# A change to a kernel

A Trainium2 kernel in raw Bass. Each change is traced through the code before it is run; then its result is given, and at the end why.

## The inputs

From the reference program:

~~~python
D_MODEL = 2048
BATCH = 1
SEQ = 256
DEPTH = 1
CONF_WIDTH = D_MODEL // 2
CONF_KERNEL = 31
SCONV_WIDTH = D_MODEL // 2
SCONV_KERNEL = 3
HEAD_DIM = 64
N_Q_HEADS = (D_MODEL // 2) // HEAD_DIM
N_KV_HEADS = 4
Q_WIDTH = N_Q_HEADS * HEAD_DIM
KV_WIDTH = N_KV_HEADS * HEAD_DIM
WINDOW = 128
BLOCK = 128
N_BRANCH = 3
D_FF = 4 * D_MODEL
RMS_EPS = 1e-6
LN_EPS = 1e-5
IN_SPLITS = (CONF_WIDTH, CONF_WIDTH,
             SCONV_WIDTH, SCONV_WIDTH, SCONV_WIDTH,
             Q_WIDTH, KV_WIDTH, KV_WIDTH,
             N_BRANCH * D_MODEL)
IN_WIDTH = sum(IN_SPLITS)
kernel_name = "hybrid_conformer_shortconv_swa_sink_block"
_drawn_inputs = setup_inputs
def setup_inputs(seed: int = 0) -> dict:
    key = jax.random.key(seed)
    ks = jax.random.split(key, 20)
    f32 = jnp.float32
    def nrm(k, shape, scale):
        return jax.random.normal(k, shape, f32) * scale
    return {
        "x": nrm(ks[0], (BATCH, SEQ, D_MODEL), 1.0),
        "norm_mix_g": 1.0 + nrm(ks[1], (DEPTH, D_MODEL), 0.02),
        "w_in": nrm(ks[2], (DEPTH, D_MODEL, IN_WIDTH), D_MODEL ** -0.5),
        "gate_b": nrm(ks[3], (DEPTH, N_BRANCH, D_MODEL), 0.02),
        "conf_dw": nrm(ks[4], (DEPTH, CONF_KERNEL, CONF_WIDTH), CONF_KERNEL ** -0.5),
        "conf_ln_g": 1.0 + nrm(ks[5], (DEPTH, CONF_WIDTH), 0.02),
        "conf_ln_b": nrm(ks[6], (DEPTH, CONF_WIDTH), 0.02),
        "w_conf_out": nrm(ks[7], (DEPTH, CONF_WIDTH, D_MODEL), CONF_WIDTH ** -0.5),
        "sconv_w": nrm(ks[8], (DEPTH, SCONV_KERNEL, SCONV_WIDTH), SCONV_KERNEL ** -0.5),
        "w_sconv_out": nrm(ks[9], (DEPTH, SCONV_WIDTH, D_MODEL), SCONV_WIDTH ** -0.5),
        "sinks": nrm(ks[10], (DEPTH, N_Q_HEADS), 0.5),
        "w_attn_out": nrm(ks[11], (DEPTH, Q_WIDTH, D_MODEL), Q_WIDTH ** -0.5),
        "w_mix_out": nrm(ks[12], (DEPTH, D_MODEL, D_MODEL), D_MODEL ** -0.5),
        "norm_ffn_g": 1.0 + nrm(ks[13], (DEPTH, D_MODEL), 0.02),
        "w_up": nrm(ks[14], (DEPTH, D_MODEL, D_FF), D_MODEL ** -0.5),
        "w_down": nrm(ks[15], (DEPTH, D_FF, D_MODEL), D_FF ** -0.5),
        "final_g": 1.0 + nrm(ks[16], (D_MODEL,), 0.02),
    }
def setup_inputs(seed=0):
    import zlib
    import numpy as np
    out = dict(_drawn_inputs(seed))
    spreads = {}
    factors = {'norm_mix_g': 2.852,
     'gate_b': 8.0,
     'conf_ln_g': 60.392,
     'conf_ln_b': 64.0,
     'sinks': 64.0,
     'norm_ffn_g': 11.644,
     'final_g': 8.469}
    for name, (base, spread) in spreads.items():
        noise = np.random.default_rng([zlib.crc32(name.encode()), seed]).standard_normal(out[name].shape)
        drawn = base * np.exp(spread * noise) if base else spread * noise
        out[name] = __import__('jax').numpy.asarray(drawn.astype(out[name].dtype))
    for name, factor in factors.items():
        out[name] = (out[name] * factor).astype(out[name].dtype)
    return out
~~~

## The kernel

This version passes the check below. Parts that the changes do not touch are left out, as marked.

~~~python
import concourse.bass as bass
from concourse import mybir
from contextlib import ExitStack
F32 = mybir.dt.float32
F32R = mybir.dt.float32r
ACT = mybir.ActivationFunctionType
ALU = mybir.AluOpType
AX = mybir.AxisListType
P = 128
D = 2048
SEQ = 256
FF = 4 * D
NT = D // P
W2 = D // 2
HT = W2 // P
TAPS = 31
TAPS3 = 3
HD = 64
HEADS = W2 // HD
KVH = 4
KVW = KVH * HD
BLK = 128
# ... lines 23 to 26 left out
COLS = 256
KT = 4
ROWS = KT * P
RING = 4
LOOKAHEAD = 3
KFULL = D // ROWS
DCOLS = 512
DKT = KT * COLS // DCOLS
DROWS = DKT * P
KDOWN = D // DROWS
NBLK = D // DCOLS
C_AVAL, C_AGATE = 0, W2
C_B, C_C, C_BH = 2 * W2, 3 * W2, 4 * W2
C_Q, C_K, C_V = 5 * W2, 6 * W2, 6 * W2 + KVW
C_G = 6 * W2 + 2 * KVW
# ... lines 42 to 47 left out
        self.slabs = []
        for n, size in enumerate(groups):
# ... lines 50 to 60 left out
        ph = phases[name] = Phase(name, trips, groups, s, g)
        s, g = s + trips * ph.nslabs, g + trips * ph.ngroups
    for name, trips, groups in (("up", 4, [KFULL] * 2), ("down", NBLK // 2, [KDOWN] * 2)):
        ph = phases[name] = Phase(name, trips, groups, s, g)
        s, g = s + trips * ph.nslabs, g + trips * ph.ngroups
    return phases
PH = plan()
# ... lines 68 to 71 left out
CHUNK_SLABS = sum(PH[name].trips * PH[name].nslabs for name in ("up", "down"))
CHUNK_GROUPS = sum(PH[name].trips * PH[name].ngroups for name in ("up", "down"))
TOTAL = PH["up"].slab0 + CHUNKS * CHUNK_SLABS
# ... lines 75 to 77 left out
T1, T3, T2, T4 = range(4)
S1, S2, S3, S4 = range(4)
P_SUMS = 5
MIX_QUADS, GATE_QUADS = 3, 6
# ... lines 82 to 88 stand in the diff
        return ph.slabs
    return [(n, i, KDOWN) for n, i in PAIR + PAIR_ENDS[last_trip(ph, c, t)]]
def quads(ph, c, t):
    if ph.name == "A" or ph.name == "mix" and t == 0:
# ... lines 93 to 108 left out
    if ph.name in ("mix", "down") and t:
# ... lines 110 to 121 left out
FORMS_LO = {("C", 3, 11): 0, ("A", 0, 2): 1, ("A", 0, 9): 2, ("A", 1, 19): 3, ("mix", 0, 1): 4, ("mix", 0, 4): 5}
H_SUMS = {("C", 3, 9): 0, ("A", 0, 0): 1, ("A", 0, 7): 2}
MIX_AT = (4, 6, 10)
MIX_SQ = (5, 6, 7, 15)
# ... lines 126 to 133 stand in the diff
            body(PH[name], c, t)
    body(PH["glu"], 0, 0)
    loop("glu", first=1)
    loop("short")
    body(PH["kv"], 0, 0)
    for t in range(PH["q"].trips):
        body(PH["q"], 0, t)
# ... lines 141 to 157 left out
def slab_of(ph, c, t, k):
    return ph.slab0 + k + t * ph.nslabs + c * CHUNK_SLABS
def group_of(ph, c, t, n):
    return ph.group0 + n + t * ph.ngroups + c * CHUNK_GROUPS
def copies(ph, c, t, n):
    return group_of(ph, 0, t, n) + 1 if ph.name != "up" else PH["B"].group0 + n + (t + c * ph.trips) * ph.ngroups + 1
def build(nc, x, norm_mix_g, w_in, gate_b, conf_dw, conf_ln_g, conf_ln_b, w_conf_out, sconv_w,
          w_sconv_out, sinks, w_attn_out, w_mix_out, norm_ffn_g, w_up, w_down, final_g, out):
    w_in, w_conf_out, w_sconv_out = w_in[0], w_conf_out[0], w_sconv_out[0]
    w_attn_out, w_mix_out, w_up, w_down = w_attn_out[0], w_mix_out[0], w_up[0], w_down[0]
    ctx = ExitStack()
    with ctx:
        def sb(name, shape, dt=F32):
            return ctx.enter_context(nc.sbuf_tensor(name, shape, dt))
        def sem(name):
            return ctx.enter_context(nc.semaphore(name))
        w_raw = sb("w_raw", [P, RING, KT, COLS])
        w_hi = sb("w_hi", [P, RING, KT, COLS], F32R)
        w_lo = sb("w_lo", [P, RING, KT, COLS], F32R)
        y_tok = sb("y_tok", [P, 2, D])
        h_hl = sb("h_hl", [P, NT, 2, SEQ], F32R)
        z_ba = sb("z_ba", [P, HT, 2, SEQ], F32R)
        merged = sb("merged", [P, NT, SEQ])
        PADL = TAPS - 1
        GLU_AT = HT * 2 * SEQ
# ... lines 183 to 185 left out
        def view(name, whole, offset, shape, dt=F32):
            return nc.alloc_sbuf_tensor_at(name, shape, dt, offset=nc.lookup_mloc(whole).addr + 4 * offset)
        z_c = view("z_c", region, 0, [P, HT, 2, SEQ], F32R)
        glu = view("glu", region, GLU_AT, [P, HT, PADL + SEQ])
# ... lines 190 to 196 left out
        x_square2 = view("x_square2", merged, W2, [P, W2])
# ... lines 198 to 201 left out
        a_forms = view("a_forms", z_ba, 0, [P, 4, 2, 4, P], F32R)
        merged_tok = view("merged_tok", merged, 0, [P, 2, D])
        square = view("square", z_ba, D, [P, DCOLS])
        q_t = sb("q_t", [P, HT, SEQ])
        w_sums = view("w_sums", q_t, 0, [P, 4, DCOLS])
        k_dup = sb("k_dup", [P, KVH, SEQ])
        v_tok = sb("v_tok", [P, 2, KVW])
        pair = [sb(f"pair{i}", [P, 2, SEQ]) for i in range(3)]
        wide_gate = sb("wide_gate", [P, 2, DCOLS])
# ... lines 211 to 216 stand in the diff
        q_now = sb("q_now", [P, 2, SEQ])
        k_now = sb("k_now", [P, 1, SEQ])
        v_now = sb("v_now", [P, 2, HD])
        assert [nc.lookup_mloc(b).addr - nc.lookup_mloc(probs).addr for b in (probs_t, q_now, k_now)] == [6144, 9216, 11264]
        mix_forms = view("mix_forms", probs, 0, [P, MIX_QUADS, 2, 4, P], F32R)
        h_forms = view("h_forms", probs, 0, [P, H_FORMS, 2, 4, P], F32R)
        gate_forms = view("gate_forms", region, GLU_AT, [P, 2, 4, DCOLS], F32R)
        gates_x = view("gates_x", wide_gate, 0, [P, 2, DCOLS])
        gates_y = view("gates_y", k_dup, 0, [P, 2, DCOLS])
# ... lines 226 to 231 left out
        stat = sb("stat", [P, SEQ])
        par = sb("par", [P, 512])
        sinkb = sb("sinkb", [P, HEADS])
        top = sb("top", [P, 2, 2, 2])
        neg_top = sb("neg_top", [P, 2, 2, 2])
        sink_d = sb("sink_d", [P, 2, 2, 2])
        sink_e = sb("sink_e", [P, 2, 2, 2])
        denom = sb("denom", [P, 2, 2, 2])
        rdenom = sb("rdenom", [P, 2, 2, 2])
# ... lines 241 to 248 stand in the diff
        hi_done, lo_done, slab_used = sem("hi_done"), sem("lo_done"), sem("slab_used")
        half_copied, half_sum, evac_done = sem("half_copied"), sem("half_sum"), sem("evac_done")
        zeroed, consts, par_t, par_ok = sem("zeroed"), sem("consts"), sem("par_t"), sem("par_ok")
        warm, rows_g_in, rows_in = sem("warm"), sem("rows_g_in"), sem("rows_in")
        x_in = [sem(f"x_in{i}") for i in range(5)]
        x_t, x_hi, h_lo, x_sq, x_sq2 = sem("x_t"), sem("x_hi"), sem("h_lo"), sem("x_sq"), sem("x_sq2")
        sum1, var1, root1, inv1, diag1, stat1, rstd1 = (sem(n) for n in (
            "sum1", "var1", "root1", "inv1", "diag1", "stat1", "rstd1"))
        glu_sig, glu_done, gated_done, short_step, z_b_f, z_b_hi, z_b_lo = (sem(n) for n in (
            "glu_sig", "glu_done", "gated_done", "short_step", "z_b_f", "z_b_hi", "z_b_lo"))
        conv_a, conv_b, conv_c = sem("conv_a"), sem("conv_b"), sem("conv_c")
        k_in, v_t, v_copied = sem("k_in"), sem("v_t"), sem("v_copied")
        q_ready, v_ready, s_ready, masked, top_step, exp_done, norm_step, t_ready, t_copied, o_ready, o_step = (
            sem(n) for n in ("q_ready", "v_ready", "s_ready", "masked", "top_step", "exp_done", "norm_step",
                             "t_ready", "t_copied", "o_ready", "o_step"))
        ln_v, ln_pe, ln_act = sem("ln_v"), sem("ln_pe"), sem("ln_act")
        bias_in, gate_sig, m_sum, m_t, m_hi, m_lo, m_f = (sem(n) for n in (
            "bias_in", "gate_sig", "m_sum", "m_t", "m_hi", "m_lo", "m_f"))
        g_bias, g_add, h_f = sem("g_bias"), sem("g_add"), sem("h_f")
        r_t, r_hi, r_sq, r_lo = sem("r_t"), sem("r_hi"), sem("r_sq"), sem("r_lo")
        sum2, var2, root2, inv2, diag2, stat2, rstd2 = (sem(n) for n in (
            "sum2", "var2", "root2", "inv2", "diag2", "stat2", "rstd2"))
        hid_f, hid_hi, hid_lo = sem("hid_f"), sem("hid_hi"), sem("hid_lo")
        f_one, f_raw, f_hi, f_lo = sem("f_one"), sem("f_raw"), sem("f_hi"), sem("f_lo")
        t_raw, t_two, t_hi, t_lo = sem("t_raw"), sem("t_two"), sem("t_hi"), sem("t_lo")
        c_full, p_one, p_sum, p_last = sem("c_full"), sem("p_one"), sem("p_sum"), sem("p_last")
        gf_in, y_sq, y_gain = sem("gf_in"), sem("y_sq"), sem("y_gain")
# ... lines 276 to 281 stand in the diff
            return t2[:, None, :].to_broadcast((P, 2, SEQ))
        def both512(row):
            return row[:, None, :].to_broadcast((P, 2, DCOLS))
# ... lines 285 to 291 stand in the diff
            return acc[:, tile // 2 % 4, tile % 2 * SEQ:(tile % 2 + 1) * SEQ]
        def bank(ph, n):
            if ph.name in ("A", "mix", "up", "down"):
                return 4 + 2 * (n % 2)
# ... lines 296 to 304 left out
        def _(sp):
            def load_x(i):
                cols = slice(*X_PARTS[i])
                sp.dma_start(y_tok[:, :, cols], x[0][:, cols].rearrange("(b p) n -> p b n", p=P)).then_inc(x_in[i], 16)
            def load_slab(ph, c, t, k):
                n, i, _ = order_of(ph, c, t)[k]
                s = slab_of(ph, c, t, k)
                if ph.name in ("B", "C", "A"):
                    b = BRANCH[ph.name]
                    col = (2 * t + n % 2 if ph.name == "A" else t) * DCOLS
                    if n > (ph.name == "A"):
                        w = (w_conf_out, w_sconv_out, w_attn_out)[b]
                    else:
                        w, col = w_in, col + (C_G + b * D)
                    row = i * DROWS
                else:
# ... lines 321 to 325 left out
                    col = t * step + starts[n]
                    row = i * (DROWS if ph.name in ("mix", "down") else ROWS)
                    if ph.name == "up":
                        col = c * D + col
                    if ph.name == "down":
                        row = c * D + row
                shared = ph.name == "B"
                if not (isinstance(s, int) and s < RING or shared and k == KDOWN):
                    sp.wait_ge(lo_done, s + (shared and k == KDOWN - 1) - (RING - 1))
                if ph.name in TOKEN_ROWS:
                    sp.dma_start(wide_rows(w_raw[:, k % RING]), w[bass.ds(row, DROWS), bass.ds(col, DCOLS)]
                                 .rearrange("(a p) n -> p a n", p=P)).then_inc(raw_full[k % RING], 16)
# ... lines 338 to 350 stand in the diff
                        sp.wait_ge(evac_done, PH["kv"].group0 + 1)
                        for half in range(2):
                            for odd in range(2):
                                sp.dma_start(k_dup[half * HD:(half + 1) * HD, odd:KVH:2, :],
                                             pair[0][odd * HD:(odd + 1) * HD, :, :]).then_inc(k_in, 16)
                    load_slab(ph, c, t, k)
                    if ph.name in ("B", "C") and k == 4:
                        load_bias(ph, t, bias_row)
# ... lines 359 to 361 left out
                    if ph.name == "down" and isinstance(c, int) and c == CHUNKS - 1 and t == 0 and k == 8:
                        sp.wait_ge(slab_used, slab_of(ph, c, 0, 0))
# ... lines 364 to 367 left out
            def rows(dst, src, done):
                sp.dma_start(dst, src).then_inc(done, 16)
            def load_rows():
                rows(rows_a[:, :], norm_ffn_g[0].rearrange("(t p) -> t p", p=P), rows_in)
                rows(rows_b[0:8, :], conf_ln_g[0].rearrange("(t p) -> t p", p=P), rows_in)
                rows(rows_b[8:16, :], conf_ln_b[0].rearrange("(t p) -> t p", p=P), rows_in)
                rows(rows_b[16:40, :], sconv_w[0].rearrange("k (t p) -> (k t) p", p=P), rows_in)
                for part in (slice(0, 16), slice(16, TAPS)):
                    rows(dw_rows[part, :], conf_dw[0][part, :], rows_in)
# ... lines 377 to 383 stand in the diff
                sp.wait_ge(scaled[i], 1)
                sp.dma_start(out[0][b * P:(b + 1) * P, cols], yg_tok[:, b, cols]).then_inc(stored, 16)
            sp.wait_ge(stored, 64)
        @block.gpsimd
        def _(pool):
# ... lines 389 to 401 left out
        def _(act):
            def hi(ph, c, t, k):
# ... lines 404 to 407 left out
                act.wait_ge(raw_full[ahead % RING], raw_count(ph, c, t, ahead))
                if not (isinstance(s, int) and s == 0):
                    act.wait_ge(slab_used, s)
                q = ahead % RING
                if ahead - 1 in quads(ph, c, t):
                    act.activation(half_rows(w_hi[:, q], 1), half_rows(w_raw[:, q], 1), ACT.Copy).then_inc(hi_done, 1)
                else:
                    act.activation(w_hi[:, q], w_raw[:, q], ACT.Copy).then_inc(hi_done, 1)
            def forms_hi(ph, c, t, k):
# ... lines 417 to 419 left out
                if k + 1 in quads(ph, c, t):
                    act.activation(forms_of(ph)[:, 0, 0:2, :], w_sums[:, 0:2, :], ACT.Copy).then_inc(t_hi, 1)
            def first_product(ph, c, t, k):
# ... lines 423 to 427 left out
                act.wait_ge(slab_used, slab_of(ph, c, t, k))
                act.activation((gate_part if ph.name == "A" else p_part)[:, :], acc[:, P_BANK["P1"], :], ACT.Copy).then_inc(p_one, 1)
            def y_squared(b, j, count):
                if count:
                    act.wait_ge(y_sq, count)
                act.activation(y_square[:, :], y_tok[:, b, j * DCOLS:(j + 1) * DCOLS], ACT.Square,
                               accum_out=part_sq[:, 1, b, j:j + 1]).then_inc(y_sq, 1)
# ... lines 435 to 441 left out
            def start_pair(i):
                act.wait_ge(x_t, i + 1)
                for e in range(2):
                    tile = 2 * i + e
                    act.activation(h_hl[:, tile, 0, :], x_turned(i)[:, e * SEQ:(e + 1) * SEQ], ACT.Copy,
                                   scale=par[:, PR_G1 + tile:PR_G1 + tile + 1]).then_inc(x_hi, 1)
            def x_squares(m):
                b, cols = m % 2, slice(m // 2 * W2, (m // 2 + 1) * W2)
                if m:
                    act.wait_ge(x_sq, m)
                for i in ((0, 1, 2), (3, 4))[m // 2]:
# ... lines 453 to 468 stand in the diff
                    act.wait_ge(done, g + 1)
                    act.activation(wide_gate[:, b, :], wide_gate[:, b, :], ACT.Sigmoid).then_inc(gate_sig, 1)
            def exps(t, p, e):
                act.wait_ge(top_step, t * 10 + 5 * p + 5)
                for b, cols in ((0, slice(0, BLK)), (1, slice(BLK, SC))):
# ... lines 474 to 478 left out
            def copy_t(t, p):
# ... lines 480 to 482 left out
                for e in range(2):
                    act.activation(probs_t[:, e, :], aux[2 + e][:, 0:SC], ACT.Copy).then_inc(t_copied, 1)
            def ln_square(i):
                act.wait_ge(ln_v, 6 + i)
                act.activation(glu[:, 4 * i:4 * i + 4, 0:SEQ], conv[:, 4 * i:4 * i + 4, :], ACT.Square).then_inc(ln_act, 1)
# ... lines 488 to 495 left out
            def ln_hi(i):
                act.wait_ge(ln_v, 25 + 4 * i)
                act.activation(z_ba[:, 4 * i:4 * i + 4, 0, :], conv[:, 4 * i:4 * i + 4, :], ACT.Copy).then_inc(ln_act, 1)
# ... lines 499 to 523 left out
            def forms_hi_of(made):
                act.wait_ge(f_raw, 2 * made + 2)
                act.activation((h_forms, mix_forms)[made // 3][:, made % 3, 0, :, :].rearrange("p f n -> p (f n)"),
                               pair[2][:, :, :].rearrange("p e n -> p (e n)"), ACT.Copy).then_inc(f_hi, 1)
# ... lines 528 to 534 left out
            def trip(ph, c, t):
                if ph == "v tokens":
                    return
                for k in range(ph.nslabs):
# ... lines 539 to 544 left out
                    n, i, size = order_of(ph, c, t)[k]
                    ends = i == size - 1
                    g = group_of(ph, c, t, n)
                    if ph.name == "B":
                        if k == 0:
                            act.wait_ge(evac_done, PH["q"].group0 + 4)
                            act.activation(q_now[:, :, :], q_t[:, bass.ds(t * 2, 2), :], ACT.Copy,
                                           scale=float(HD) ** -0.5).then_inc(q_ready, 1)
                            act.wait_ge(k_in, 64)
                            act.activation(k_now[:, :, :], k_dup[:, bass.ds(t, 1), :], ACT.Copy).then_inc(q_ready, 1)
                        for p in range(2):
                            if k == AT["copy"][p]:
                                copy_t(t, p)
# ... lines 558 to 567 stand in the diff
                        act.wait_ge(slab_used, slab_of(ph, c, t, k) + 1)
                        if not (isinstance(g, int) and g == 0):
                            act.wait_ge(half_sum, g)
                        b = bank(ph, n)
                        act.activation(second[:, :, :], acc[:, b:b + 2, SEQ:], ACT.Copy).then_inc(half_copied, 1)
                    if ph.name == "glu":
                        if ends and n == 1:
                            act.wait_ge(evac_done, g + 1)
                            act.activation(gate[:, :, :], pair[1][:, :, :], ACT.Sigmoid).then_inc(glu_sig, 1)
                    if ph.name == "short" and ends and n == 2:
                        act.wait_ge(z_b_f, t + 1)
                        act.activation(z_ba[:, bass.ds(t * 2, 2), 0, :], pair[2][:, :, :], ACT.Copy).then_inc(z_b_hi, 1)
# ... lines 580 to 629 left out
        def _(dve):
# ... lines 631 to 659 left out
            def forms_lo(ph, c, t, k, part):
                dve.wait_ge(t_hi, quad_of(ph, c, t, k) * 2 + part + 1)
                two = slice(2, 4) if part == 0 else slice(0, 2)
                dve.tensor_tensor(forms_of(ph)[:, 1, two, :], w_sums[:, two, :], forms_of(ph)[:, 0, two, :].bitcast(F32),
                                  ALU.subtract).then_inc(t_lo, 1)
            def token_sums(ph, c, t):
                base = P_SUMS * pair_of(ph, c, t)
                g = group_of(ph, c, t, 0)
                last = last_trip(ph, c, t)
# ... lines 669 to 722 left out
            def gate_sums(t, step):
# ... lines 724 to 742 left out
                if step:
                    n = step - 1
                    g, row = ((gates_x, bias_row), (gates_y, bias_y))[n]
# ... lines 746 to 753 left out
            def merge(t, n):
                j = 2 * t + n
                cols, g = slice(j * DCOLS, (j + 1) * DCOLS), PH["A"].group0 + 4 * t + 2 + n
                dve.wait_ge(slab_used, slab_of(PH["A"], 0, t, 19 + 4 * n) + 1)
                for b, done, count in ((0, half_sum, 2), (1, evac_done, 1)):
# ... lines 759 to 761 left out
                    dve.tensor_tensor(product[:, :], acc[:, 4 + 2 * n + b, :], (gates_x, gates_y)[n][:, b, :],
                                      ALU.mult).then_inc(done, count)
                    dve.wait_ge(done, PH["A"].group0 + 4 * t + 2 + 2 * n if not b else g + 1)
                    dve.tensor_tensor(m, m, product[:, :], ALU.add).then_inc(m_sum, 1)
            def gains(j):
                cols = slice(j * DCOLS, (j + 1) * DCOLS)
# ... lines 768 to 776 stand in the diff
                    tile = 2 * i + e
                    dve.scalar_tensor_tensor(h_hl[:, tile, 1, :], x_turned(i)[:, e * SEQ:(e + 1) * SEQ],
                                             par[:, PR_G1 + tile:PR_G1 + tile + 1], h_hl[:, tile, 0, :].bitcast(F32),
                                             ALU.mult, ALU.subtract).then_inc(h_lo, 1)
# ... lines 781 to 790 stand in the diff
                dve.tensor_copy(par[:, 0:PR_A], aux[3][:, 0:PR_A]).then_inc(par_ok, 1)
                dve.tensor_copy(par[:, PR_LNG:PR_LNG + PR_B], aux[3][:, PR_LNG:PR_LNG + PR_B]).then_inc(par_ok, 1)
                dve.tensor_copy(par[:, PR_DW:PR_DW + HT * TAPS], aux[3][:, PR_DW:PR_DW + HT * TAPS]).then_inc(par_ok, 1)
                dve.memset(glu[:, :, 0:PADL], 0.0).then_inc(par_ok, 1)
            def spread_diagonal(done):
                for b in range(2):
                    dve.tensor_scalar(stat[:, b * P:(b + 1) * P], ident[:, :], mix_stat[:, 3, b:b + 1], None,
                                      ALU.mult).then_inc(done, 1)
            def mean_eps(dst, src, scale, eps, done):
                dve.tensor_scalar(dst, src, scale, eps, ALU.mult, ALU.add).then_inc(done, 1)
            def tap(tile, k, step, at):
# ... lines 802 to 804 left out
                if k == 0:
                    dve.tensor_scalar(dst, src, w, None, ALU.mult).then_inc(step, 1)
                else:
                    if at is not None:
                        dve.wait_ge(step, at)
                    dve.scalar_tensor_tensor(dst, src, w, dst, ALU.mult, ALU.add).then_inc(step, 1)
            def top_of(t, p):
                dve.wait_ge(s_ready, t * 2 + p + 1)
                for e in range(2):
                    dve.tensor_tensor(probs[:, p, e, :], aux[e][:, 0:SC], mask[:, :], ALU.add).then_inc(masked, 1)
                dve.wait_ge(masked, t * 4 + 2 * p + 2)
                dve.reduce_max(top[:, p, :, 0], probs[:, p, :, 0:BLK], AX.X).then_inc(top_step, 1)
                dve.reduce_max(top[:, p, :, 1], probs[:, p, :, BLK:SC], AX.X).then_inc(top_step, 1)
# ... lines 818 to 821 left out
                dve.tensor_scalar(neg_top[:, p], top[:, p], -1.0, None, ALU.mult).then_inc(top_step, 1)
                dve.tensor_tensor(sink_d[:, p], sink, top[:, p], ALU.subtract).then_inc(top_step, 1)
# ... lines 824 to 913 left out
            def final_block(c, t):
# ... lines 915 to 936 left out
                def scale(b, half):
                    part = slice(half * W2, (half + 1) * W2)
                    dve.tensor_scalar(yg_tok[:, b, part], yg_tok[:, b, part], tok_stat[:, 2, b:b + 1], None,
                                      ALU.mult).then_inc(scaled[2 * b + half], 1)
                dve.wait_ge(p_sum, P_SUMS * (pair_of(PH["down"], c, t) + 1))
# ... lines 942 to 958 left out
            def trip(ph, c, t):
                if ph == "v tokens":
                    dve.wait_ge(v_t, 1)
                    dve.tensor_copy(v_tok[:, :, :].rearrange("p b n -> p (b n)"), aux[2][:, :]).then_inc(v_copied, 1)
                    return
                for k in range(ph.nslabs):
                    if ph.name == "B":
                        for p in range(2):
                            if k == AT["norm"][p]:
                                normalise(t, p)
                        if k == 0:
                            dve.wait_ge(v_copied, 1)
# ... lines 971 to 977 stand in the diff
                        spread_diagonal(diag1)
                    if k + 3 in quads(ph, c, t):
                        forms_second(ph, c, t, k + 3)
                    if k == 15 and paired(ph, c, t) and ph.name != "A":
# ... lines 982 to 991 left out
                    n, i, size = order_of(ph, c, t)[k]
                    s, g, ends = slab_of(ph, c, t, k), group_of(ph, c, t, n), i == size - 1
                    if ph.name == "down" and not last_trip(ph, c, t):
                        continue
                    if last_trip(ph, c, t):
                        if k == 8:
                            token_sums(ph, c, t)
                        if k in (9, 10):
                            dve.wait_ge(p_sum, P_SUMS * pair_of(ph, c, t))
                            gains(k - 9)
# ... lines 1002 to 1027 stand in the diff
                        forms_lo_of(step_of(FORMS_LO, ph, t, k))
                    if step_of(H_SUMS, ph, t, k) is not None:
                        h_sums(step_of(H_SUMS, ph, t, k))
                    if step_of(MERGED_AT, ph, t, k) is not None:
# ... lines 1032 to 1046 left out
                    if ph.name == "up" and isinstance(c, int) and c == 0 and isinstance(t, int) and t == 0:
                        if k == 0:
                            dve.wait_ge(r_sq, 2 * NBLK)
                            dve.reduce_sum(mix_stat[:, 0, :], part_sq[:, 0, :, :], AX.X).then_inc(sum2, 1)
# ... lines 1051 to 1134 left out
                    elif ph.name in BRANCH:
                        cols = bass.ds(t * DCOLS, DCOLS)
                        for b, done in ((0, half_sum), (1, evac_done)):
                            dve.wait_ge(gate_sig, t * 2 + (ORDER[ph.name] * 2 * NBLK + b + 1))
                            m = merged_tok[:, b, cols]
                            if ph.name == "B":
                                dve.tensor_tensor(m, acc[:, bank(ph, n) + b, :], wide_gate[:, b, :], ALU.mult).then_inc(done, 1)
                            else:
# ... lines 1143 to 1145 left out
                                dve.tensor_tensor(product[:, :], acc[:, bank(ph, n) + b, :], wide_gate[:, b, :],
                                                  ALU.mult).then_inc(done, 1)
# ... lines 1148 to 1151 left out
                    elif ph.name == "up":
# ... lines 1153 to 1155 left out
                        dve.scalar_tensor_tensor(pair[n][:, :, :], pair[n][:, :, :], 0.0, pair[n][:, :, :], ALU.max,
                                                 ALU.mult).then_inc(hid_f, 1)
# ... lines 1158 to 1161 left out
                        dve.tensor_tensor(m_hl[:, bass.ds(j * 2, 2), 1, :], pair[n][:, :, :],
                                          m_hl[:, bass.ds(j * 2, 2), 0, :].bitcast(F32), ALU.subtract).then_inc(hid_lo, 1)
# ... lines 1164 to 1167 left out
                    else:
                        j = t * 2 + n
                        cols = bass.ds(j * DCOLS, DCOLS)
                        for b, done in ((0, half_sum), (1, evac_done)):
                            dve.tensor_tensor(y_tok[:, b, cols], acc[:, bank(ph, n) + b, :], y_tok[:, b, cols],
                                              ALU.add).then_inc(done, 1)
# ... lines 1174 to 1190 stand in the diff
                             act_hl[:, kt, :, :].rearrange("p h n -> p (h n)")) for m in range(2)]
                    narrow = [(acc[:, b + m, 0:SEQ], w_lo[:, q, a, m * P:(m + 1) * P],
                               act_hl[:, kt, 0, :]) for m in range(2)]
                    if first:
                        for m in range(2):
                            pe.matmul(*wide[m], start=True, stop=False)
                        for m in range(2):
                            last = pe.matmul(*narrow[m], start=False, stop=False)
                    else:
                        for m in range(2):
# ... lines 1201 to 1207 stand in the diff
                pe.wait_ge(lo_done, s + 1)
                if i == 0:
                    pe.wait_ge(evac_done, g - 1)
                b = bank(ph, n)
                hi, lo = wide_rows(w_hi[:, q]), wide_rows(w_lo[:, q])
                order = [(a, m) for a in range(DKT) for m in range(2)]
                for a, m in order:
                    kt = i * DKT + a
                    first, final = kt == 0, kt == size * DKT - 1
# ... lines 1217 to 1221 left out
                    last = pe.matmul(acc[:, b + m, :], h_l, hi[:, a, :], start=False, stop=final)
                last.then_inc(slab_used, 1)
            def closing_slabs(ph, c, t):
                for m in range(2):
                    for k in range(12, 16):
                        n, i, size = order_of(ph, c, t)[k]
                        s, q = slab_of(ph, c, t, k), k % RING
                        hi, lo = wide_rows(w_hi[:, q]), wide_rows(w_lo[:, q])
                        if m == 0:
                            pe.wait_ge(lo_done, s + 1)
                            pe.wait_ge(hid_lo, c * 8 + (i + 1))
                        for a in range(DKT):
# ... lines 1234 to 1238 left out
                            last = pe.matmul(acc[:, 4 + 2 * n + m, :], h_l, hi[:, a, :], start=False, stop=final)
# ... lines 1240 to 1243 left out
            def products_quad(ph, c, t, k):
# ... lines 1245 to 1262 left out
                pe.wait_ge(lo_done, s + 1)
                product(4, whole(0, 2 * i + 1), loaded(w_x, 1), False, closing)
                pe.wait_ge(t_lo, quad * 2 + 1)
                last = product(5, whole(1, 2 * i + 1), summed(T4), False, closing)
                if closing:
                    last.then_inc(c_full, 1)
                pe.wait_ge(lo_done, s + 2)
                pe.wait_ge(f_lo, c * 4 + (stored + 1 + {"A": 0, "mix": H_FORMS, "down": AHEAD_FORMS}[ph.name]))
                last = product(6, form(S4), loaded(w_y, 1), False, closing)
                if closing:
                    last.then_inc(c_full, 1)
# ... lines 1274 to 1279 left out
                product(P_BANK["P1"], whole(0, 2 * i), loaded(w_x, 0), first, final).then_inc(slab_used, 1)
# ... lines 1281 to 1283 left out
                product(P_BANK["P5"], form(S1), summed(T1), first, final).then_inc(slab_used, 1)
            def transposed(dst, src):
                return pe.transpose(dst, src, ident[0:src.shape[0], 0:src.shape[0]])
            def sum_over_partitions(src_done, value, done):
                pe.wait_ge(src_done, value)
                pe.matmul(aux[2][:, 0:SEQ], ones[:, :], stat[:, :], start=True, stop=True).then_inc(done, 1)
            pe.wait_ge(consts, 2)
            pe.wait_ge(rows_g_in, 16)
            transposed(aux[3][:, PR_G1:PR_G1 + NT], rows_g[:, :]).then_inc(par_t, 1)
            for _ in range(WARM):
                pe.matmul(acc[:, 0, 0:P], ones[:, :], ident[:, :], start=True, stop=True)
# ... lines 1295 to 1313 stand in the diff
                transposed(aux[3][:, PR_LNG:PR_LNG + PR_B], rows_b[:, :])
                for j in range(HT):
                    at = PR_DW + j * TAPS
                    last = transposed(aux[3][:, at:at + TAPS], dw_rows[:, j * P:(j + 1) * P])
                last.then_inc(par_t, 1)
            def scores(t, p):
# ... lines 1320 to 1324 left out
                for b, cols in ((0, slice(0, BLK)), (1, slice(BLK, SC))):
                    for e in range(2):
                        part = slice(e * HD, (e + 1) * HD)
                        last = pe.matmul(aux[e][:, cols], q_now[part, p, b * BLK:(b + 1) * BLK],
                                         k_now[part, 0, 0:(b + 1) * BLK],
                                         start=True, stop=True)
                last.then_inc(s_ready, 1)
            def transposes(t, p):
                pe.wait_ge(norm_step, t * 12 + 6 * p + 6)
                for e in range(2):
                    for b in range(3):
                        cols = slice(b * BLK, (b + 1) * BLK)
                        last = transposed(aux[2 + e][:, cols], probs[:, p, e, cols])
                last.then_inc(t_ready, 1)
            def values(t, p):
# ... lines 1340 to 1342 left out
                for b, block in ((0, 0), (0, 1), (1, 1)):
                    for e in range(2):
                        keys = (b + block) * BLK
                        last = pe.matmul(aux[p][e * HD:(e + 1) * HD, block * BLK:(block + 1) * BLK], v_now[:, b, :],
                                         probs_t[:, e, keys:keys + BLK], start=b == 0, stop=b == block)
                last.then_inc(o_ready, 1)
            OPERAND = {"B": z_ba, "C": z_c, "A": z_ba}
            def trip(ph, c, t):
                if ph == "v tokens":
                    pe.wait_ge(evac_done, PH["kv"].group0 + 2)
                    for b in range(2):
                        for e in range(2):
                            last = transposed(aux[2][:, b * KVW + e * P:b * KVW + (e + 1) * P],
                                              pair[1][:, e, b * P:(b + 1) * P])
                    last.then_inc(v_t, 1)
                    return
# ... lines 1359 to 1373 stand in the diff
                            if k == AT["scores"][p]:
                                scores(t, p)
                            if k == AT["transpose"][p]:
                                transposes(t, p)
# ... lines 1378 to 1401 left out
                    if ph.name == "up":
                        pe.wait_ge(r_lo, KT * (i + 1))
# ... lines 1404 to 1424 left out
            def transpose_merged(j):
# ... lines 1426 to 1428 left out
                for m in range(4):
                    tile = 4 * j + m
                    for b in range(2):
                        last = transposed(merged_t(tile)[:, b * P:(b + 1) * P], merged_tok[:, b, tile * P:(tile + 1) * P])
                    if m % 2:
                        last.then_inc(m_t, 1)
            def transpose_mix(j):
# ... lines 1436 to 1441 left out
                for m in range(4):
                    tile = 4 * j + m
                    for b in range(2):
                        last = transposed(mix_t(tile)[:, b * P:(b + 1) * P], y_tok[:, b, tile * P:(tile + 1) * P])
# ... lines 1446 to 1467 left out
~~~

## The check

Each version is built for the chip and then run in the instruction-level simulator with its race detector on. The run must end, and the outputs must be finite and agree with the reference within bounds. A version can fail by a data race, a semaphore race, a deadlock, NaN or inf, wrong values, a read of memory that it has not written, or a refusal by the build. The simulator fills memory that was never written with NaN and refuses most reads of bytes that still belong to an earlier tile. The race detector takes semaphore waits and drains, with what follows from them, as order. Queue order serves between TensorE's matmuls and transposes, except in the row-tile case below; on another engine it does not order a compute instruction's write after an earlier compute instruction's read, whatever the distance. It also counts as data races, when nothing orders them, two engines on one PSUM bank and 32-partition quadrant, reads included; two matmuls from different row tiles of one tiling mode into one bank and quadrant; and two Pool instructions in which different Q7 cores both read or both write the same 16 partitions, the cores being counted from each operand's start partition. A wait on an engine's compute instruction covers its earlier compute instructions. Most reads of SBUF or PSUM bytes last written under another tensor's name are refused, padding included.

## Change 1, to the kernel above

~~~diff
--- before.py
+++ after.py
@@ -82,7 +82,13 @@
 H_FORMS, AHEAD_FORMS = 3, 6
 def last_trip(ph, c, t):
     return ph.name == "down" and isinstance(c, int) and c == CHUNKS - 1 and isinstance(t, int) and t == ph.trips - 1
+OPENING = [(0, 0), (1, 0), (0, 1), (1, 1), (0, 2), (0, 3), (1, 2), (1, 3)]
+HALVES = 3
+def opening(ph, c, t):
+    return ph.name == "glu" and isinstance(t, int) and t == 0
 def order_of(ph, c, t):
+    if opening(ph, c, t):
+        return [(n, i, KFULL) for n, i in OPENING]
     if ph.name == "A":
         return [(n, i, KDOWN) for n, i in PAIR + PAIR_ENDS[False]] + ph.slabs[16:]
     if not (ph.name == "down" or ph.name == "mix" and t == 0):
@@ -126,8 +132,8 @@
 def step_of(table, ph, t, k):
     return table.get((ph.name, t, k)) if isinstance(t, int) else None
 X_PARTS = ((0, 256), (256, 512), (512, 1024), (1024, 1536), (1536, 2048))
-WARM = 6
-WARM_GAP = 6
+WARM = 3
+WARM_GAP = 3
 def walk(eng, body):
     def loop(name, c=0, first=0):
         with eng.Fori(first, PH[name].trips) as t:
@@ -211,6 +217,8 @@
         second = view("second", wide_gate, 0, [P, 2, SEQ])
         gate = view("gate", wide_gate, DCOLS, [P, 2, SEQ])
         p_part = view("p_part", wide_gate, DCOLS, [P, DCOLS])
+        gated = sb("gated", [P, 2, (TAPS3 - 1) + SEQ])
+        bias_row = view("bias_row", gated, 0, [P, DCOLS])
         product = view("product", pair[0], 0, [P, DCOLS])
         probs = sb("probs", [P, 2, 2, SC])
         probs_t = sb("probs_t", [P, 2, SC])
@@ -241,8 +249,6 @@
         tok_stat = sb("tok_stat", [P, 4, 2])
         part_sq = sb("part_sq", [P, 2, 2, NBLK])
         mix_stat = sb("mix_stat", [P, 4, 2])
-        gated = sb("gated", [P, 2, (TAPS3 - 1) + SEQ])
-        bias_row = view("bias_row", gated, 0, [P, DCOLS])
         acc = ctx.enter_context(nc.psum_tensor("acc", [P, 8, 512], F32))
         aux = [acc[:, 4 + i, :] for i in range(4)]
         raw_full = [sem(f"raw_full{i}") for i in range(RING)]
@@ -276,6 +282,8 @@
         y_add = sem("y_add")
         sum3, var3, root3, rstd3, stored = (sem(n) for n in ("sum3", "var3", "root3", "rstd3", "stored"))
         half_ready = sem("half_ready")
+        early_in = [sem(f"early_in{i}") for i in range(HALVES)]
+        early_hi, early_lo = sem("early_hi"), sem("early_lo")
         scaled = [sem(f"scaled{i}") for i in range(4)]
         block = ctx.enter_context(nc.Block())
         def both(t2):
@@ -285,7 +293,7 @@
         def wide_rows(slab):
             return slab.rearrange("p (k b) n -> p k (b n)", k=DKT)
         def x_turned(i):
-            return (aux[0], aux[1], aux[2], acc[:, 2, :], acc[:, 3, :])[i % 5]
+            return aux[i % 3]
         def merged_t(tile):
             return acc[:, tile // 2 % 4, tile % 2 * SEQ:(tile % 2 + 1) * SEQ]
         def mix_t(tile):
@@ -338,13 +346,21 @@
                 else:
                     sp.dma_start(w_raw[:, k % RING], w[bass.ds(row, ROWS), bass.ds(col, COLS)]
                                  .rearrange("(a p) n -> p a n", p=P)).then_inc(raw_full[k % RING], 16)
+            def load_half(s, half):
+                n, i, _ = order_of(PH["glu"], 0, 0)[s]
+                two = slice(half * 2, half * 2 + 2)
+                row, col = i * ROWS + half * 2 * P, (C_AVAL, C_AGATE)[n]
+                sp.dma_start(w_raw[:, s, two], w_in[row:row + 2 * P, col:col + COLS]
+                             .rearrange("(a p) n -> p a n", p=P)).then_inc(raw_full[s] if half else early_in[s], 16)
             def trip(ph, c, t):
                 if ph == "v tokens":
                     return
                 for k in range(ph.nslabs):
-                    if ph.name == "glu" and isinstance(t, int) and t == 0:
-                        if k in (1, 2, 3):
-                            load_x(k + 1)
+                    if opening(ph, c, t):
+                        if k < HALVES:
+                            continue
+                        if k in (4, 5):
+                            load_x(k - 1)
                         if k == 6:
                             load_rows()
                     if ph.name == "q" and k == 2 and t == 0:
@@ -377,7 +393,14 @@
                 rows(sinkb[:, :], sinks.to_broadcast((P, HEADS)), rows_in)
             rows(rows_g[:, :], norm_mix_g[0].rearrange("(t p) -> t p", p=P), rows_g_in)
             load_x(0)
+            load_half(0, 0)
+            load_half(1, 0)
             load_x(1)
+            load_half(0, 1)
+            load_x(2)
+            load_half(1, 1)
+            load_half(2, 0)
+            load_half(2, 1)
             walk(sp, trip)
             for i in range(4):
                 b, cols = i // 2, slice((i % 2) * W2, (i % 2 + 1) * W2)
@@ -453,16 +476,23 @@
                     act.wait_ge(x_in[i], 16)
                 act.activation(x_square[:, :], y_tok[:, b, cols], ACT.Square,
                                accum_out=part_sq[:, 0, b, m // 2:m // 2 + 1]).then_inc(x_sq, 1)
-            def prologue(s):
-                act.wait_ge(raw_full[s], 16)
-                act.activation(w_hi[:, s], w_raw[:, s], ACT.Copy).then_inc(hi_done, 1)
+            def early(s, half):
+                two = slice(half * 2, half * 2 + 2)
+                act.wait_ge(raw_full[s] if half else early_in[s], 16)
+                act.activation(w_hi[:, s, two], w_raw[:, s, two], ACT.Copy).then_inc(hi_done if half else early_hi, 1)
             act.wait_ge(consts, 1)
             act.activation(tok_stat[:, 1, 0:1], ones[:, 0:1], ACT.Sqrt).then_inc(warm, 1)
+            early(0, 0)
             act.wait_ge(par_ok, 1)
-            for i in range(8):
-                start_pair(i)
-                if i in (1, 3, 5):
-                    prologue(i // 2)
+            start_pair(0)
+            early(1, 0)
+            start_pair(1)
+            early(0, 1)
+            start_pair(2)
+            early(1, 1)
+            start_pair(3)
+            early(2, 0)
+            early(2, 1)
             def gates(ph, t):
                 g = group_of(ph, 0, t, 0)
                 for b, done in ((0, half_sum), (1, evac_done)):
@@ -558,10 +588,18 @@
                             for e in range(2):
                                 if k == AT["exp"][p][e]:
                                     exps(t, p, e)
-                    if ph.name == "glu" and isinstance(t, int) and t == 0:
-                        if k in (1, 2, 3):
-                            x_squares(k - 1)
+                    if opening(ph, c, t):
+                        if k == 0:
+                            x_squares(0)
+                            x_squares(1)
+                            start_pair(4)
+                            start_pair(5)
+                        if k == 2:
+                            start_pair(6)
+                            start_pair(7)
+                            x_squares(2)
                         if k == 3:
+                            x_squares(3)
                             act.wait_ge(var1, 1)
                             act.activation(mix_stat[:, 2, :], mix_stat[:, 1, :], ACT.Sqrt).then_inc(root1, 1)
                     if ends and ph.name not in TOKEN_ROWS:
@@ -768,9 +806,11 @@
                 dve.wait_ge(gf_in, 16)
                 for b in range(2):
                     dve.tensor_tensor(yg_tok[:, b, cols], y_tok[:, b, cols], gf_row[:, cols], ALU.mult).then_inc(y_gain, 1)
-            def prologue(s):
-                dve.wait_ge(hi_done, s + 1)
-                dve.tensor_tensor(w_lo[:, s], w_raw[:, s], w_hi[:, s].bitcast(F32), ALU.subtract).then_inc(lo_done, 1)
+            def early(s, half):
+                two = slice(half * 2, half * 2 + 2)
+                dve.wait_ge(hi_done if half else early_hi, s + 1)
+                dve.tensor_tensor(w_lo[:, s, two], w_raw[:, s, two], w_hi[:, s, two].bitcast(F32),
+                                  ALU.subtract).then_inc(lo_done if half else early_lo, 1)
             def start_pair(i):
                 dve.wait_ge(x_hi, 2 * i + 2)
                 for e in range(2):
@@ -781,10 +821,16 @@
             dve.wait_ge(par_t, 1)
             dve.tensor_copy(par[:, PR_G1:PR_G1 + NT], aux[3][:, PR_G1:PR_G1 + NT]).then_inc(par_ok, 1)
             dve.wait_ge(par_ok, 1)
-            for i in range(8):
-                start_pair(i)
-                if i in (1, 3, 5):
-                    prologue(i // 2)
+            early(0, 0)
+            start_pair(0)
+            early(1, 0)
+            start_pair(1)
+            early(0, 1)
+            start_pair(2)
+            early(1, 1)
+            start_pair(3)
+            early(2, 0)
+            early(2, 1)
             def parameters():
                 dve.memset(gated[:, :, 0:TAPS3 - 1], 0.0).then_inc(par_ok, 1)
                 dve.wait_ge(par_t, 2)
@@ -971,7 +1017,7 @@
                             dve.wait_ge(consts, 5)
                             dve.tensor_copy(v_now[:, :, :], v_tok[:, :, bass.ds(t * HD, HD)]).then_inc(v_ready, 1)
                         taps_b(t, k, 0)
-                    if ph.name == "glu" and isinstance(t, int) and t == 0 and k == 4:
+                    if opening(ph, c, t) and k == 5:
                         dve.wait_ge(root1, 1)
                         dve.reciprocal(mix_stat[:, 3, :], mix_stat[:, 2, :]).then_inc(inv1, 1)
                         dve.wait_ge(inv1, 1)
@@ -1002,26 +1048,23 @@
                         if k == 12:
                             final_block(c, t)
                         continue
-                    if ph.name == "glu" and isinstance(t, int) and t == 0:
-                        if k == 1:
-                            for i in (3, 4):
-                                dve.wait_ge(x_in[i], 16)
-                            dve.tensor_tensor(x_square2[:, :], y_tok[:, 1, W2:], y_tok[:, 1, W2:], ALU.mult).then_inc(x_sq2, 1)
-                            dve.wait_ge(x_sq2, 1)
-                            dve.reduce_sum(part_sq[:, 0, 1, 1:2], x_square2[:, :], AX.X).then_inc(x_sq2, 1)
-                        if k == 3:
-                            dve.wait_ge(x_sq, 3)
-                            dve.wait_ge(x_sq2, 2)
+                    if opening(ph, c, t):
+                        if k in (0, 2):
+                            start_pair(4 + k)
+                            start_pair(5 + k)
+                        if k == 4:
+                            dve.wait_ge(x_sq, 4)
                             dve.reduce_sum(mix_stat[:, 0, :], part_sq[:, 0, :, 0:2], AX.X).then_inc(sum1, 1)
                             dve.wait_ge(sum1, 1)
                             mean_eps(mix_stat[:, 1, :], mix_stat[:, 0, :], 1.0 / D, RMS_EPS, var1)
+                        if k == 5:
                             continue
-                        if k == 4:
+                        if k == 6:
                             dve.wait_ge(stat1, 1)
                             dve.tensor_copy(rstd[:, :], aux[0][:, 0:SEQ]).then_inc(rstd1, 1)
                             dve.wait_ge(rstd1, 1)
-                            n, i, size = ph.slabs[3]
-                            s, g, ends = slab_of(ph, c, t, 3), group_of(ph, c, t, n), True
+                            n, i, size = order_of(ph, c, t)[5]
+                            s, g, ends = slab_of(ph, c, t, 5), group_of(ph, c, t, n), True
                         if k == 7:
                             parameters()
                     if step_of(FORMS_LO, ph, t, k) is not None:
@@ -1174,17 +1217,17 @@
             walk(dve, trip)
         @block.tensor
         def _(pe):
-            def products(ph, c, t, k, act_hl):
-                n, i, size = ph.slabs[k]
+            def products(ph, c, t, k, act_hl, half=None):
+                n, i, size = order_of(ph, c, t)[k]
                 s, g, q = slab_of(ph, c, t, k), group_of(ph, c, t, n), k % RING
-                pe.wait_ge(lo_done, s + 1)
+                if half == 0:
+                    pe.wait_ge(early_lo, s + 1)
+                else:
+                    pe.wait_ge(lo_done, s + 1)
                 if i == 0 and not (isinstance(g, int) and g < 2):
                     pe.wait_ge(evac_done, g - 1)
                 b = bank(ph, n)
-                for a in range(KT):
-                    if isinstance(s, int) and s == 1 and a == 3:
-                        transpose_x(6)
-                        transpose_x(7)
+                for a in range(KT) if half is None else (2 * half, 2 * half + 1):
                     kt = i * KT + a
                     first, final = kt == 0, kt == size * KT - 1
                     wide = [(acc[:, b + m, :], w_hi[:, q, a, m * P:(m + 1) * P],
@@ -1201,7 +1244,8 @@
                             pe.matmul(*narrow[m], start=False, stop=False)
                         for m in range(2):
                             last = pe.matmul(*wide[m], start=False, stop=final)
-                last.then_inc(slab_used, 1)
+                if half != 0:
+                    last.then_inc(slab_used, 1)
             def products_as(ph, c, t, k, act_hl):
                 n, i, size = order_of(ph, c, t)[k]
                 s, g, q = slab_of(ph, c, t, k), group_of(ph, c, t, n), k % RING
@@ -1295,19 +1339,30 @@
             def transpose_x(i):
                 if i in (0, 1, 2, 4, 6):
                     pe.wait_ge(x_in[(0, 1, 2, 2, 3, 3, 4)[i]], 16)
-                if i >= 5:
-                    pe.wait_ge(h_lo, 2 * (i - 4))
+                if i >= 3:
+                    pe.wait_ge(h_lo, 2 * (i - 2))
                 for e in range(2):
                     for b in range(2):
                         last = transposed(x_turned(i)[:, e * SEQ + b * P:e * SEQ + (b + 1) * P],
                                           y_tok[:, b, (2 * i + e) * P:(2 * i + e + 1) * P])
                 last.then_inc(x_t, 1)
             transpose_x(0)
-            transpose_x(1)
             for _ in range(WARM_GAP):
                 pe.matmul(acc[:, 0, 0:P], ones[:, :], ident[:, :], start=True, stop=True)
-            transpose_x(2)
-            transpose_x(3)
+            def first_slabs():
+                def part(s, half):
+                    if s != 1:
+                        pe.wait_ge(h_lo, KT * order_of(PH["glu"], 0, 0)[s][1] + 2 * half + 2)
+                    products(PH["glu"], 0, 0, s, h_hl, half)
+                part(0, 0)
+                transpose_x(1)
+                part(1, 0)
+                transpose_x(2)
+                transpose_x(3)
+                part(0, 1)
+                part(1, 1)
+                part(2, 0)
+                part(2, 1)
             def parameters():
                 pe.wait_ge(rows_in, 7 * 16)
                 transposed(aux[3][:, 0:PR_A], rows_a[:, :])
@@ -1359,15 +1414,18 @@
                 for k in range(ph.nslabs):
                     n, i, size = order_of(ph, c, t)[k]
                     operand = h_hl
-                    if ph.name == "glu" and isinstance(t, int) and t == 0:
-                        if k == 1:
-                            transpose_x(4)
-                            transpose_x(5)
+                    if opening(ph, c, t):
+                        if k == 0:
+                            first_slabs()
+                        if k < HALVES:
+                            continue
+                        if k in (3, 4):
+                            transpose_x(2 * k - 2)
+                            transpose_x(2 * k - 1)
                         if n == 0:
                             pe.wait_ge(h_lo, KT * (i + 1))
-                        if k == 6:
+                        if k == 7:
                             spread_rstd(diag1, stat1, aux[0][:, 0:SEQ])
-                        if k == 7:
                             parameters()
                     if ph.name == "B":
                         for p in range(2):
~~~

### Trace

1. Hunks in order.
- OPENING, HALVES=3 and `opening()`; `order_of` gives glu trip 0 a new slab order.
- WARM and WARM_GAP go from 6 to 3.
- `gated` and `bias_row` are allocated earlier, before `product` and `probs`.
- Semaphores early_in[0..2], early_hi and early_lo are added.
- `x_turned` uses `aux[i % 3]` (banks 4, 5, 6) instead of five slots that included banks 2 and 3.
- SP: `load_half`; slabs 0 to 2 come in halves; load_x(3) and load_x(4) move to k=4 and 5.
- ACT: `early` halves mixed with start_pair 0..3; pairs 4..7 and x_squares 0..3 go into trip k=0, 2, 3.
- DVE: `early` halves; the reciprocal moves from k=4 to k=5; the x_square2 work is removed; var1 moves from k=3 to k=4; the skipped evacuation moves to k=5 and its replacement to k=6.
- PE: `products` gains `half`; transpose_x waits change; `first_slabs`; T4..T7 at k=3, 4; spread_rstd at k=7.

2. Layout. `gated` is [P,2,258] fp32, and only its position changes. The printed assert compares addresses relative to `probs`, and nothing between `probs` and `k_now` moved. `bias_row` follows its parent. Size is unchanged.

3. Slab identity. Does `load_half` fetch what `order_of` says? s=0 is (0,0): row 0, col C_AVAL. s=1 is (1,0): col C_AGATE. s=2 is (0,1): row 512. Halves are rows 0..255 and 256..511 into a=0,1 and a=2,3. raw_full[s] still gains exactly 16, from the second half; the first half has its own semaphore. No wait mixes two DMAs.

4. Split counts. ACT `early` raises early_hi to 1, 2, 3 and hi_done to 1, 2, 3, in s order. DVE waits early_hi or hi_done at s+1 and raises early_lo and lo_done likewise. Slabs 0 to 2 are done at the end of both prologues, as in the removed `prologue(i // 2)` for i=1, 3, 5. PE half 0 waits early_lo s+1 and half 1 waits lo_done s+1. slab_used rises once per slab through `if half != 0`. These close.

5. PSUM slots of x. T3 overwrites bank 4, last read by start_pair(0). `pe.wait_ge(h_lo, 2 * (i - 2))` gives 2, which is both DVE steps of pair 0, and those followed x_hi 2. T7 reuses bank 5 from pair 4 and waits for 10, pairs 0..4 done. spread_rstd into bank 4 waits diag1, issued by DVE at k=5 after pair 6 at k=2. Different live pairs sit in different banks, so no collision is seen.

6. First PE steps against the prologues. PE: T0; part(0,0) needs h_lo 2 and early_lo 1; T1; part(1,0) needs early_lo 2; T2, T3; part(0,1) needs h_lo 4 and lo_done 1; part(1,1) needs lo_done 2; part(2,0) needs h_lo 6; part(2,1) needs h_lo 8. ACT and DVE run early(0,0), pair 0, early(1,0), pair 1, early(0,1), pair 2, early(1,1), pair 3, early(2,0), early(2,1). Pair 1 needs T1, which follows part(0,0), whose needs are met. Pair 3 needs T3, which needs only h_lo 2. part(1,·) reads tiles already covered by the waits of part(0,·). No circle here.

7. Trip k=0 to 2. ACT k=0: pairs 4 and 5 need x_t 6, from T4 and T5 at PE k=3, which stand before products of slab 3 and need h_lo 4 and 6. DVE k=0 does pairs 4 and 5. PE k=3 then needs lo_done 4. ACT k=2: pairs 6 and 7 need x_t 8, from PE k=4, where T7 needs h_lo 10, made at DVE k=0. load_x(3) and load_x(4) stand ahead of slabs 4 and 5 on SP, whose lo_done waits of 1 and 2 are met in the prologue. Progress holds.

8. Statistics at k=3 and 4. ACT at k=3:
`x_squares(3)`, then `act.wait_ge(var1, 1)`, then Sqrt into root1.
DVE raises var1 only at `if k == 4:`, in `mean_eps(..., var1)`. Before the change both sides used k=3. What does DVE do at k=4 before that block, and does it need ACT beyond k=3?

9. Place of the DVE low part. The call that makes w_lo for the running slab is in left-out lines. The printed lines bound it: `if ph.name == "down" and not last_trip(ph, c, t): continue` stands above the opening block, and PE waits `lo_done` for every down slab, so the split must be issued above that `continue`, hence above the opening block in the same iteration. Three slabs are ready at entry, LOOKAHEAD is 3, and `forms_second(ph, c, t, k + 3)` has the same lead, so iteration k makes slab k+3. At k=4 this is slab 7.

10. What slab 7 needs. Its low part is raw minus `w_hi`, so DVE must wait for hi_done 8. ACT's `hi` waits `slab_used, s`, with none at s=0; slot (k+3)%4 was last used by slab k-1, count k, which fits a lead of 3. So slab 7's high part is issued in ACT iteration k=4. ACT iteration 3 must end first, and it ends with the wait on var1.

11. The run: ACT finishes hi(6), x_squares(3), and stops at var1 ≥ 1 with hi_done 7. DVE finishes k=3 with lo(6) on hi_done 7, enters k=4, and stops at hi_done 8. The x_sq wait and mean_eps stand after it. Only DVE raises var1 and only ACT raises hi_done, so neither moves. Before the change DVE k=3 needed hi_done 7, made by ACT before its var1 wait, and then raised var1. The shift to k=4 on one side alone closes the circle.

12. Could another engine break it? PE at k=6 needs lo_done 7 and may run; at k=7 it waits diag1, which needs inv1, root1 and var1. SP's slab 11 needs lo_done 8. All end stuck.

13. Remaining places. part_sq[0,1,1], formerly from the DVE reduce, is now x_squares(3)'s accum_out, and DVE waits x_sq 4. Group 0 ends at k=5 and is evacuated at k=6 with slab 5; group 1 ends at k=7. DVE k=6 waits stat1 from PE k=7, before products(7). These would hold if reached.

14. Weighing. The half-slab split, the bank reuse and the transposes all trace clean. The one fault is the wait circle between ACT k=3 (var1) and DVE k=4 (hi_done 8), fixed on every schedule because both queues are in order. It rests on the inferred position of the unseen low-part call, which the `continue` strongly supports. Forecast: the run stops in a deadlock early in the first glu trip.

Verdict before the run: it deadlocks (chance of passing: 14 in 100).

### Result

The version deadlocked.

~~~text
DeadlockException: Deadlock detected!
simulate(): machine quiescent with 50 timeline(s) still parked — deadlock:
  core 0 I-12755: parked on SemWait { wait: SyncWait { sync_type: semaphore, id: 96, ant_name: Some("barrier_Pool_Activation_PE_DVE_SP_gather"), wait_mode: sem_ge_imm, wait_value: Some(4), wait_reg: None }, receive_overhead_ns: 8 }
  core 0 I-12761: parked on SemWait { wait: SyncWait { sync_type: semaphore, id: 105, ant_name: Some("lo_done"), wait_mode: sem_ge_reg, wait_value: None, wait_reg: Some("SP_tmp_115") }, receive_overhead_ns: 0 }
  core 0 I-1570: parked on SemWait { wait: SyncWait { sync_type: semaphore, id: 128, ant_name: Some("var1"), wait_mode: sem_ge_imm, wait_value: Some(1), wait_reg: None }, receive_overhead_ns: 8 }
  core 0 I-3642: parked on SemWait { wait: SyncWait { sync_type: semaphore, id: 104, ant_name: Some("hi_done"), wait_mode: sem_ge_imm, wait_value: Some(8), wait_reg: None }, receive_overhead_ns: 7 }
[cut]
~~~

## Trying a fix

Steps 8 to 11 of the trace found this circle: I-1570 is ACT at k=3 waiting for var1 1, and I-3642 is DVE at k=4 waiting for hi_done 8. The SP wait on lo_done follows from it; the list is cut. DVE must raise var1 at k=3.

~~~diff
--- before.py
+++ after.py
@@ -1053,5 +1053,5 @@
                             start_pair(4 + k)
                             start_pair(5 + k)
-                        if k == 4:
+                        if k == 3:
                             dve.wait_ge(x_sq, 4)
                             dve.reduce_sum(mix_stat[:, 0, :], part_sq[:, 0, :, 0:2], AX.X).then_inc(sum1, 1)
~~~

ACT reaches x_sq 4 at k=3 before it waits for var1, so DVE can take the sum there and raise var1 before it needs hi_done 8. The reciprocal at k=5 still finds root1, and the evacuation at k=6 still follows stat1. No count or space changes. The remaining risk is a second fault that the early stop hid, in the changed bank reuse, the moved gated buffer or left-out lines. Chance of passing: 85 in 100.

The patched version passed the check.

The run confirms that the circle is gone and no second fault stood behind it; the patched version was not run on a chip. It cures the fault and gives up one iteration of the sum's delay. "DVE must raise var1 at k=3" is too strong: if ACT issues `hi` for slab 7 ahead of its opening block at k=4, as the trace infers from left-out lines, ACT's wait and Sqrt could move to k=4, since `root1` is first awaited at k=5.

## Why change 1 failed

The deciding rule comes from the code and the message: an engine held at a wait issues nothing later in its stream. Before the change, DVE raised `var1` at k=3, where seven high parts were enough, and ACT had issued those before it waited. A chip would hang too; the Trainium skill's page on debugging hangs names unsatisfiable semaphore waits as a cause.

The trace in hindsight. The forecast was right. Steps 8 to 11 decided it: step 8 spotted that only DVE's side moved, and step 11 named the pair of waits. Steps 9 and 10 rested on left-out lines: the place of DVE's low-part call and of ACT's `hi` call, and the lead of three slabs. The message supports that count. The patched version keeps every other line of the change, so it settles for the simulator the doubts that steps 2 to 7 and 13 took up: the half slabs, the reuse of banks 4 to 6, the order of the first PE steps and the statistics.

To carry over. When a change moves the increment of a semaphore to a later iteration on one engine, check that the engine waiting on it does not hold back, behind that wait, work which the incrementing engine needs to reach the new place.
